# A change to a kernel

A Trainium2 kernel in Tile. Each change is traced through the code before it is run; then its result is given, and at the end why.

## The inputs

From the reference program:

~~~python
D_MODEL = 1024
BATCH = 1
SEQ = 128
DEPTH = 2
DEC_BATCH = 1
DEC_SEQ = 256
PAST_LEN = 128
GRID_W = 64
CHUNK = 128
MLSTM_HEADS = 4
MLSTM_HD = D_MODEL // (2 * MLSTM_HEADS)
MLSTM_W = MLSTM_HEADS * MLSTM_HD
N_GATE_COLS = 4 * MLSTM_HEADS
CONV_W = D_MODEL // 2
CONV_K = 31
CONV_PAD = CONV_K // 2
RET_HEADS = 4
RET_HD = D_MODEL // (2 * RET_HEADS)
RET_W = RET_HEADS * RET_HD
N_BRANCH = 3
FFN_HIDDEN = -(-8 * D_MODEL // (3 * 256)) * 256
ROPE_BASE = 10000.0
LN_EPS = 1e-5
DEEPNORM_ALPHA = (2.0 * DEPTH) ** 0.25
DEEPNORM_BETA = (8.0 * DEPTH) ** -0.25
IN_SIZES = (MLSTM_W, MLSTM_W, MLSTM_W, MLSTM_W, N_GATE_COLS, CONV_W, CONV_W,
            RET_W, RET_W, RET_W, RET_W, N_BRANCH * D_MODEL)
IN_WIDTH = sum(IN_SIZES)
kernel_name = 'hybrid_mlstm_conformer_retention_diffusion_step'
~~~

The reference program's inputs, by name, type and shape:

~~~text
x_prompt: float32 [1, 128, 1024]
x_sample: float32 [1, 256, 1024]
state_mlstm_C: float32 [1, 2, 2, 4, 128, 128]
state_mlstm_n: float32 [1, 2, 2, 4, 128]
state_mlstm_m: float32 [1, 2, 2, 4]
state_ret_S: float32 [1, 2, 2, 4, 128, 128]
c: float32 [1, 1024]
c_ctx: float32 [1024]
ada_w: float32 [2, 1024, 6144]
ada_b: float32 [2, 6144]
in_w: float32 [2, 1024, 8208]
mlstm_gate_b: float32 [2, 4, 4]
mlstm_norm_w: float32 [2, 512]
mlstm_out_w: float32 [2, 512, 1024]
conv_w: float32 [2, 31, 512]
conv_b: float32 [2, 512]
conv_ln_w: float32 [2, 512]
conv_ln_b: float32 [2, 512]
conv_out_w: float32 [2, 512, 1024]
ret_decay: float32 [2, 2, 4]
ret_norm_w: float32 [2, 512]
ret_out_w: float32 [2, 512, 1024]
out_w: float32 [2, 1024, 1024]
ln1_w: float32 [2, 1024]
ln1_b: float32 [2, 1024]
ln2_w: float32 [2, 1024]
ln2_b: float32 [2, 1024]
ffn_w13: float32 [2, 1024, 5632]
ffn_w2: float32 [2, 2816, 1024]
~~~

## The kernel

This version passes the check below. Parts that the changes do not touch are left out, as marked.

~~~python
from contextlib import ExitStack
import numpy as np
import concourse.bass as bass
import concourse.tile as tile
from concourse import mybir
from concourse._compat import with_exitstack
F32 = mybir.dt.float32
F32R = mybir.dt.float32r
AF = mybir.ActivationFunctionType
ALU = mybir.AluOpType
P = 128
D = 1024
KT = 8
T = 384
NT = 3
DEPTH = 2
NH = 4
W = 512
FF = 2816
KF = FF // P
CK = 31
PAD = 15
CW = 399
UW = 429
ALPHA = (2.0 * DEPTH) ** 0.25
KSC = 128.0 ** -0.5
EPS = 1e-5
BIG = 3.0e38
M6 = 11
WRAW = 3
WADA = 1
TAPS1, TAPS2 = 2.0, 4.5
FILL = 0.3
LEADN = 4
AORD = {(0, 0): ((1, 1, 0, 16),), (0, 1): ((0, 1),), (0, 4): ((1, 2, 0, 16),), (0, 5): ((0, 2),),
        (1, 3): ((1, 3, 0, 16),), (1, 5): ((0, 3),)}
URG = 200
AFF = 5
WHI = 5
WLO = 4
NB = {512: 3, 429: 4, T: 6, 256: 4, P: 4}
O_MQ, O_MK, O_MV, O_MO, O_MG = 0, 512, 1024, 1536, 2048
O_CA, O_CG = 2064, 2576
O_RQ, O_RK, O_RV, O_RG, O_GM = 3088, 3600, 4112, 4624, 5136
C_ID, C_SELM, C_UO = 0, 128, 130
C_OL, C_MF, C_MB, C_J = C_UO + 128, C_UO + 384, C_UO + 512, C_UO + 768
C_SEL = C_J + 4
C_DIST = C_SEL + 8
C_COS = C_DIST + T
C_SIN = C_COS + 256
C_S16 = C_SIN + 256
C_W = C_S16 + 16
def const_array():
    f = np.float32
    a = np.zeros((P, C_W), f)
    j = np.arange(P)[:, None]
# ... lines 57 to 83 left out
    for c in range(16):
        a[c, C_S16 + c] = 1
        a[16 + c, C_S16 + c] = 1
    return a
@with_exitstack
def tile_kernel(ctx: ExitStack, tc: tile.TileContext, a: dict, o: list):
    nc = tc.nc
    mm = nc.tensor.matmul
    tr = nc.tensor.transpose
    act = nc.scalar.activation
    tt = nc.vector.tensor_tensor
    ts_ = nc.vector.tensor_scalar
    stt = nc.vector.scalar_tensor_tensor
    y_prompt, y_sample, new_C, new_n, new_m, new_S = o
    ctx.enter_context(nc.allow_non_contiguous_dma(reason="small vectors and strided weight columns"))
    cst = ctx.enter_context(tc.tile_pool(name="cst", bufs=1))
    wp = ctx.enter_context(tc.tile_pool(name="wp", bufs=1))
    big = ctx.enter_context(tc.tile_pool(name="big", bufs=1))
    sm = ctx.enter_context(tc.tile_pool(name="sm", bufs=1))
    pp = ctx.enter_context(tc.tile_pool(name="pp", bufs=8, space=bass.MemoryType.PSUM))
    dr = ctx.enter_context(tc.tile_pool(name="dr", bufs=1, space=bass.MemoryType.DRAM))
    def psum(name="ps"):
        return pp.tile([P, 512], F32, tag="ps", name=name)
    def m6(shape=(P, 4, T), dt=F32, name="m6"):
        return big.tile(list(shape), dt, tag="m6", name=name, bufs=M6)
    def tmp(shape, tag, bufs=2, dt=F32):
        n = 1
        for v in shape[1:]:
            n *= v
        if n in NB and bufs != 1:
            return sm.tile(list(shape), dt, tag=f"w{n}", name=tag, bufs=NB[n])
        return sm.tile(list(shape), dt, tag=tag, name=tag, bufs=bufs)
    threads = []
    fillers = []
    dvq = []
    rate = {"fill": 0.0, "acc": 0.0, "taps": 0.0, "tacc": 0.0}
    def urgent():
        return tc.high_priority(offset=URG)
    def spawn(gen, delay=0):
        th = [delay, gen]
        threads.append(th)
        return th
    def step(th):
        try:
            th[0] = next(th[1]) or 0
        except StopIteration:
            threads.remove(th)
    def finish(th):
        while th in threads:
            step(th)
    def fill(n=1):
        for _ in range(min(n, len(fillers))):
            fillers.pop(0)()
    def taps(n):
        for _ in range(min(n, len(dvq))):
            dvq.pop(0)()
    def tick(w=1.0):
        for th in list(threads):
            if th[0] > 0:
                th[0] -= 1
            else:
                step(th)
        rate["acc"] += w * rate["fill"]
        while rate["acc"] >= 1.0:
            rate["acc"] -= 1.0
            fill()
        rate["tacc"] += w * rate["taps"]
        n = int(rate["tacc"])
        rate["tacc"] -= n
        taps(n)
    craw = cst.tile([P, 2, KT], F32, tag="craw", name="craw")
    nc.sync.dma_start(craw[:, 0, :], a["c_ctx"].rearrange("(k p) -> p k", p=P))
    nc.sync.dma_start(craw[:, 1, :], a["c"].rearrange("o (k p) -> p (o k)", p=P))
    cc = cst.tile([P, C_W], F32, tag="cc", name="cc")
    nc.sync.dma_start(cc[:, 0:C_UO], a["consts"][:, 0:C_UO])
    ident = cc[:, C_ID:C_ID + P]
    selm = cc[:, C_SELM:C_SELM + 2]
    UO = cc[:, C_UO:C_UO + P]
    OL = cc[:, C_OL:C_OL + 256]
    MF = cc[:, C_MF:C_MF + 256]
    MB = cc[:, C_MB:C_MB + 256]
    jcol = [cc[:, C_J + i:C_J + i + 1] for i in range(4)]
    dist = cc[:, C_DIST:C_DIST + T]
    cosE = cc[:, C_COS:C_COS + 256]
    sinE = cc[:, C_SIN:C_SIN + 256]
    sel16 = cc[0:32, C_S16:C_S16 + 16]
    x = [cst.tile([P, D], F32, tag=f"x{t}", name=f"x{t}") for t in range(NT)]
    cs = cst.tile([P, KT, 32], F32, tag="cs", name="cs")
    nc.vector.memset(cs, 0.0)
    for m in range(2):
        act(cs[:, :, m], craw[:, m, :], AF.Silu)
    half = cst.tile([P, 4], F32, tag="half", name="half")
    nc.gpsimd.memset(half, -0.5)
    def split(hi, lo, src):
        nc.scalar.copy(hi, src)
        tt(lo, src, hi.bitcast(F32), op=ALU.subtract)
    def wraw(src, nk=4):
        raw = wp.tile([P, 4, 512], F32, tag="wraw", name="wraw", bufs=WRAW)[:, 0:nk, :]
        nc.sync.dma_start(raw, src.rearrange("(k p) f -> p k f", p=P))
        return raw
    def whl(shape, *srcs):
        hi = wp.tile(shape, F32R, tag="whi", name="whi", bufs=WHI)
        lo = wp.tile(shape, F32R, tag="wlo", name="wlo", bufs=WLO)
        k = 0
        for src in srcs:
            n = src.shape[1]
            split(hi[:, k:k + n, :], lo[:, k:k + n, :], src)
            k += n
        return hi, lo
    def wrows(src, nk):
        out = []
        for k0 in range(0, nk, 4):
            n = min(4, nk - k0)
            raw = wraw(src[k0 * P:(k0 + n) * P, :], n)
            for k in range(0, n, 2):
                hi, lo = whl([P, 2, 512], raw[:, k:k + 2, :])
                out += [(hi[:, i, :], lo[:, i, :]) for i in range(2)]
        return out
    def wcols(src, nk, ncols):
        cw = 1024 // nk
        for c0 in range(0, ncols, 512):
            n = min(512, ncols - c0)
            raws = []
            for k in range(0, nk, 4):
                raw = wp.tile([P, 4, n], F32, tag="wraw", name="wraw", bufs=WRAW)
                nc.sync.dma_start(raw, src[k * P:(k + 4) * P, c0:c0 + n].rearrange("(k p) f -> p k f", p=P))
                raws.append(raw)
            for q0 in range(0, n, 2 * cw):
                parts = [whl([P, nk, cw], *[r[:, :, q:q + cw] for r in raws]) for q in range(q0, min(n, q0 + 2 * cw), cw)]
                for hi, lo in parts:
                    for j in range(0, cw, P):
                        yield [(hi[:, k, j:j + P], lo[:, k, j:j + P]) for k in range(nk)]
    def accum(out, pairs, first=True, last=True):
        n = len(pairs)
        for i, ((sh, sl), (vh, vl)) in enumerate(pairs):
            mm(out, sh, vh, start=(first and i == 0), stop=False)
            mm(out, sh, vl, start=False, stop=False)
            mm(out, sl, vh, start=False, stop=(last and i == n - 1))
    class Act:
        def __init__(self, nk, name):
            self.t = [(m6(dt=F32R, name=name + "h"), m6(dt=F32R, name=name + "l")) for _ in range((nk + 3) // 4)]
        def part(self, k, s=slice(0, T)):
            h, l_ = self.t[k // 4]
            return h[:, k % 4, s], l_[:, k % 4, s]
        def put(self, k, src):
            split(*self.part(k), src)
        def put4(self, q, t, src):
            s = slice(t * P, (t + 1) * P)
            h, l_ = self.t[q]
            split(h[:, :, s], l_[:, :, s], src)
    def colsA(src, ncols, ha, nk, evac, first=0):
        for j, w in enumerate(wcols(src, nk, ncols)):
            ps = psum()
            accum(ps[:, 0:T], [(w[k], ha.part(k)) for k in range(nk)])
            evac(ps[:, 0:T], first + j)
            tick(nk / KT)
    def tokB(ha, w, t, mid=None):
        ps = psum()
        s = slice(t * P, (t + 1) * P)
        pairs = [(ha.part(k, s), w[k]) for k in range(len(w))]
        if mid is None:
            accum(ps, pairs)
        else:
            n = len(w) * LEADN // 8
            accum(ps, pairs[:n], True, False)
            mid()
            accum(ps, pairs[n:], False, True)
        return ps
    def make_hT(ha, t, S, B):
        m = 0 if t == 0 else 1
        for q in range(2):
            ps = psum()
            for j in range(4):
                f = 4 * q + j
                tr(ps[:, j * P:(j + 1) * P], x[t][:, f * P:(f + 1) * P], ident)
            with urgent():
                hf = tmp((P, 4, P), "hf")
                for j in range(4):
                    f = 4 * q + j
                    act(hf[:, j, :], ps[:, j * P:(j + 1) * P], AF.Identity,
                        bias=B[:, f, m:m + 1], scale=S[:, f, m:m + 1])
                h, l_ = ha.t[q]
                s = slice(t * P, (t + 1) * P)
                nc.vector.tensor_copy(h[:, :, s], hf)
                tt(l_[:, :, s], hf, h[:, :, s].bitcast(F32), op=ALU.subtract)
    def rstd(out, var, shape):
        ve = tmp(shape, "rs_ve")
        ts_(ve, var, EPS, None, op0=ALU.add)
        nc.gpsimd.tensor_tensor(out, ve, half[:, 0:shape[1]], op=ALU.pow)
    def log_sigmoid(out, src, n):
        ab = tmp(n, "ls_ab", 1)
# ... lines 275 to 277 left out
        mn = tmp(n, "ls_mn", 1)
        ts_(mn, src, 0.0, None, op0=ALU.min)
        d = tmp(n, "ls_d", 1)
        ts_(d, e, 2.0, None, op0=ALU.add)
        r = tmp(n, "ls_r", 1)
        nc.vector.reciprocal(r, d)
        s = tmp(n, "ls_s", 1)
        tt(s, e, r, op=ALU.mult)
        s2 = tmp(n, "ls_s2", 1)
        tt(s2, s, s, op=ALU.mult)
        p = tmp(n, "ls_p0", 1)
        ts_(p, s2, 1.0 / 17.0, None, op0=ALU.mult)
        for i in range(7, 0, -1):
            q = tmp(n, f"ls_p{i % 2}", 1)
            stt(q, p, 1.0 / (2 * i + 1), s2, op0=ALU.add, op1=ALU.mult)
            p = q
        q = tmp(n, "ls_q", 1)
        stt(q, p, 1.0, s, op0=ALU.add, op1=ALU.mult)
        stt(out, q, -2.0, mn, op0=ALU.mult, op1=ALU.add)
    modT = [cst.tile([P, 3, 16, 2], F32, tag=f"modT{l}", name=f"modT{l}") for l in range(DEPTH)]
    gdr = [[[dr.tile([1, D], F32, tag=f"g{l}{s}{m}", name=f"g{l}{s}{m}") for m in range(2)] for s in range(2)]
           for l in range(DEPTH)]
    def mrows():
        rows = sm.tile([P, 512], F32, tag="mrows", name="mrows", bufs=1)
        nc.gpsimd.memset(rows, 0.0)
        return rows
    def ada_steps(l, b):
        st = {}
        def one(k):
            def go():
                if k == 0:
                    st["ps"] = psum("adaps")
                    rows = st["rows"] = mrows()
                    for m in range(2):
                        nc.sync.dma_start(rows[m::32],
                                          a["ada_b"][l, b * 2048:(b + 1) * 2048].rearrange("(g n) -> g n", n=512))
                wt = wp.tile([P, 2048], F32, tag="wada", name="wada", bufs=WADA)
                nc.sync.dma_start(wt, a["ada_w"][l, k * P:(k + 1) * P, b * 2048:(b + 1) * 2048])
                for g in range(4):
                    mm(st["ps"][32 * g:32 * g + 32, :], cs[:, k, :], wt[:, 512 * g:512 * g + 512],
                       start=(k == 0), stop=(k == KT - 1))
                if k == KT - 1:
                    rows = st["rows"]
                    tt(rows, st["ps"], rows, op=ALU.add)
                    if b > 0:
                        g0 = 0 if b == 1 else 2
                        for m in range(2):
                            for g in range(2):
                                r = 32 * (g0 + g) + m
                                nc.gpsimd.dma_start(gdr[l][b - 1][m][0:1, g * 512:(g + 1) * 512], rows[r:r + 1, :])
            return go
        def fin():
            ps = psum()
            for q in range(4):
                tr(ps[:, q * P:(q + 1) * P], st["rows"][:, q * P:(q + 1) * P], ident)
            nc.vector.tensor_copy(
                modT[l][:, b, :, :].rearrange("p (g q) m -> p q g m", q=4),
                ps.rearrange("p (q g r) -> p q g r", q=4, r=32)[:, :, :, 0:2])
        return [one(k) for k in range(KT)] + [fin]
    def mod_affine(shift, scale, w, b):
        S = tmp((P, KT, 2), "modS")
        ts_(S, scale, 1.0, None, op0=ALU.add)
        B = tmp((P, KT, 2), "modB")
        for m in range(2):
            tt(B[:, :, m], S[:, :, m], b, op=ALU.mult)
            tt(B[:, :, m], B[:, :, m], shift[:, :, m], op=ALU.add)
            tt(S[:, :, m], S[:, :, m], w, op=ALU.mult)
        return S, B
    def ln_consts(l, s):
        srcs = [gdr[l][s][m][0:1, :] for m in range(2)] + [a[f"ln{s + 1}_{nm}"][l:l + 1, :] for nm in ("w", "b")]
        tiles = [m6((P, 3, 512), name="lnc") for _ in range(3)]
        got = []
        for i in range(8):
            g = tiles[i // 3][:, i % 3, :]
            hf = i % 2
            nc.sync.dma_start(g, srcs[i // 2][:, hf * 512:(hf + 1) * 512].to_broadcast([P, 512]))
            got.append(g)
        return {(k, hf): got[2 * k + hf] for k in range(4) for hf in range(2)}
    bns = {}
    def resid(t, hf, ps, lc, first, stats):
        s = slice(hf * 512, (hf + 1) * 512)
        g = tmp((P, 512), "gmix")
        tt(g, ps, lc[0 if t == 0 else 1, hf], op=ALU.mult)
        if first:
            stt(x[t][:, s], x[t][:, s], ALPHA, g, op0=ALU.mult, op1=ALU.add)
        else:
            tt(x[t][:, s], x[t][:, s], g, op=ALU.add)
        if stats:
            if hf == 0:
                bns[t] = tmp((P, 2, 6), f"bn{t}", 1)
            nc.vector.bn_stats(bns[t][:, hf, :], x[t][:, s])
    def norm(t, lc=None):
        mv = tmp((P, 2), "mv")
        nc.vector.bn_aggr(mv, bns.pop(t))
        rs = tmp((P, 1), "rs")
        rstd(rs, mv[:, 1:2], (P, 1))
        for hf in range(2):
            v = x[t][:, hf * 512:(hf + 1) * 512]
            if lc is None:
                ts_(v, v, mv[:, 0:1], rs, op0=ALU.subtract, op1=ALU.mult)
            else:
                stt(v, v, mv[:, 0:1], lc[2, hf], op0=ALU.subtract, op1=ALU.mult)
                stt(v, v, rs, lc[3, hf], op0=ALU.mult, op1=ALU.add)
    def affines(lc):
        for t in range(NT):
            for hf in range(2):
                v = x[t][:, hf * 512:(hf + 1) * 512]
                tc.keep_in_program_order(tt(v, v, lc[2, hf], op=ALU.mult))
                tt(v, v, lc[3, hf], op=ALU.add)
                yield 0
    def proj(src, w, lc, first, final=False, after=None):
        nk = w.shape[0] // P
        late = []
        for hf in range(2):
            wl = wrows(w[:, hf * 512:(hf + 1) * 512], nk)
            for t in range(NT):
                ps = tokB(src, wl, t)
                if final and hf == 1:
                    with urgent():
                        resid(t, hf, ps, lc, first, final)
                        norm(t, lc if after is None else None)
                else:
                    resid(t, hf, ps, lc, first, final)
                if final and hf == 1:
                    if after is None:
                        put_out(t)
                    else:
                        late.append(t)
                        if len(late) > 1:
                            after(late.pop(0))
                tick()
        return lambda: [after(t) for t in late]
    def put_out(t):
        for hf in range(2):
            s = slice(hf * 512, (hf + 1) * 512)
            if t == 0:
                nc.sync.dma_start(y_prompt[0, :, s], x[0][:, s])
            else:
                nc.sync.dma_start(y_sample[0, (t - 1) * P:t * P, s], x[t][:, s])
    def pv(l, v, n):
        return pvec[:, l, v:v + n]
    def put_v(dst, e):
        return lambda ps, t: nc.scalar.copy(dst[:, t, :, 0:e], ps.rearrange("p (h e) -> p h e", e=e))
    def alloc_v():
        v1 = sm.tile([P, NT, NH, 129], F32, tag="v1", name="v1", bufs=1)
        nc.gpsimd.memset(v1[:, :, :, 128:129], 1.0)
        return v1
    def mixing(l, ha, v1, rv):
        inw = a["in_w"][l]
        C0 = sm.tile([P, 2, NH, 129], F32, tag="st", name="C0", bufs=1)
# ... lines 428 to 441 left out
        R = tmp((P, T), "R", 1)
        RM = tmp((P, T), "RM", 1, F32R)
# ... lines 444 to 446 left out
        def gates(ps):
            GG = m6((P, NT, 3, P), name="GG")
# ... lines 449 to 455 left out
            with urgent():
                nc.vector.tensor_copy(natG, pt[:, 0:48].rearrange("p (t c) -> p t c", c=16))
                gv = natG.rearrange("p t (d g h) -> p t d g h", d=2, g=2)
                X = tmp((P, NT, 2, NH), "X", 1)
# ... lines 460 to 497 left out
        def scores(kT, qT, h):
            b1, b2 = psum("sc1"), psum("sc2")
            mm(b1[:, 0:P], kT[:, h, 0:P], qT[:, h, 0:P], start=True, stop=True)
            mm(b1[:, P:T], kT[:, h, P:256], qT[:, h, P:T], start=True, stop=True)
            mm(b2[:, 0:256], kT[:, h, 256:T], qT[:, h, P:T], start=True, stop=True)
            return b1, b2
        def knat(kT):
            ps = psum()
            for h in range(NH):
                tr(ps[:, h * P:(h + 1) * P], kT[:, h, 0:P], ident)
            kn = sm.tile([P, NH, P], F32, tag="kn", name="kn", bufs=1)
            nc.scalar.copy(kn, ps.rearrange("p (h e) -> p h e", e=P))
            return kn
        def headnorm(src, dst, h):
            mvv = tmp((P, NT, 2), "hmv")
            for t in range(NT):
                bn = tmp((P, 6), "hbn")
                nc.vector.bn_stats(bn, src[t])
                nc.vector.bn_aggr(mvv[:, t, :], bn)
            rs = tmp((P, NT), "hrs")
            rstd(rs, mvv[:, :, 1], (P, NT))
            nb = tmp((P, NT), "hnb")
            stt(nb, mvv[:, :, 0], -1.0, rs, op0=ALU.mult, op1=ALU.mult)
            for t in range(NT):
                act(dst[:, t, h, :], src[t], AF.Identity, bias=nb[:, t:t + 1], scale=rs[:, t:t + 1])
# ... lines 523 to 596 left out
        def rheads():
            hcN = m6((P, NT, NH, P), name="hcN")
            hc.append(hcN)
            S0 = sm.tile([P, 2, NH, P], F32, tag="st", name="S0", bufs=1)
# ... lines 601 to 612 left out
            for h in range(NH):
# ... lines 614 to 642 left out
                ob = psum("rvo")
                mm(ob[:, 0:P], pa[:, 0:P], rv[:, 0, h, :], start=True, stop=True)
                for i in range(2):
                    s = slice(P + i * P, 256 + i * P)
                    mm(ob[:, s], pa[:, P + i * P:256 + i * P], rv[:, 1, h, :], start=True, stop=False)
                    mm(ob[:, s], pb[:, i * P:(i + 1) * P], rv[:, 2, h, :], start=False, stop=False)
                    mm(ob[:, s], qx[0][:, i * P:(i + 1) * P], S0[:, 0, h, :], start=False, stop=False)
                    mm(ob[:, s], qx[1][:, i * P:(i + 1) * P], S0[:, 1, h, :], start=False, stop=True)
                sn = psum("snew")
                for d in range(2):
                    mm(sn[:, d * P:(d + 1) * P], kws[d], rv[:, 0, h, :], start=True, stop=True)
                cns = tmp((P, 2, P), "cns", 1)
                nc.scalar.copy(cns, sn[:, 0:256].rearrange("p (d e) -> p d e", e=P))
                nc.gpsimd.dma_start(new_S[0, l, :, h].rearrange("d p e -> p d e"), cns)
                headnorm([ob[:, t * P:(t + 1) * P] for t in range(NT)], hcN, h)
        def roped(dst, sc):
            def go(ps, j):
                xs = tmp((P, T), "ropex")
                act(xs[:, P:T], ps[:, P:T], AF.Copy, scale=sc)
                act(dst[:, j, 0:P], ps[:, 0:P], AF.Copy, scale=sc)
                sh = tmp((P, 256), "ropes")
                nc.vector.stream_shuffle(sh, xs[:, P:T], [i ^ 1 for i in range(32)])
                tt(sh, sh, sinE, op=ALU.mult)
                tt(dst[:, j, P:T], xs[:, P:T], cosE, op=ALU.mult)
                tt(dst[:, j, P:T], dst[:, j, P:T], sh, op=ALU.add)
            return go
        def put_sig(ps, j):
            act(xc[:, j, :], ps, AF.Sigmoid)
        def put_u(ps, j):
            s_ = xc[:, j, :]
            u = tmp((P, UW), "u")
            nc.gpsimd.memset(u, 0.0)
            tt(u[:, PAD:PAD + P], ps[:, 0:P], s_[:, 0:P], op=ALU.mult)
            tt(u[:, 2 * PAD + P:2 * PAD + T], ps[:, P:T], s_[:, P:T], op=ALU.mult)
            st = {}
            def tap(k):
                def go():
                    wk = cwt[:, l, 4 * k + j:4 * k + j + 1]
                    if k == 0:
                        st["a"] = tmp((P, UW), "cacc")
                        ts_(st["a"][:, 0:CW], u[:, 0:CW], wk, pv(l, V_CB + j, 1), op0=ALU.mult, op1=ALU.add)
                    elif k < CK - 1:
                        ac = st["a"][:, 0:CW]
                        tc.keep_in_program_order(stt(ac, u[:, k:k + CW], wk, ac, op0=ALU.mult, op1=ALU.add))
                    else:
                        for o0, o1, n in ((0, 0, P), (P, P + PAD, 256)):
                            stt(xc[:, j, o0:o0 + n], u[:, k + o1:k + o1 + n], wk, st["a"][:, o1:o1 + n],
                                op0=ALU.mult, op1=ALU.add)
                return go
            dvq.extend(tap(k) for k in range(CK))
        def put_mo(ps, j):
            act(moT[:, j, :], ps, AF.Sigmoid)
        def put_rg(ps, j):
            s_ = tmp((P, T), "sig")
            act(s_, ps, AF.Sigmoid)
            tt(rgT[:, j, :], ps, s_, op=ALU.mult)
        def gated(src, gT, vec, A_):
            for h in range(NH):
                ps = psum()
                for t in range(NT):
                    tr(ps[:, t * P:(t + 1) * P], src[:, t, h, :], ident)
                f = tmp((P, T), "gf")
                stt(f, ps[:, 0:T], pv(l, vec + h, 1), gT[:, h, :], op0=ALU.mult, op1=ALU.mult)
                A_.put(h, f)
                yield 0
        wg = tmp((P, KT, 16), "wg")
        nc.sync.dma_start(wg, inw[:, O_MG:O_MG + 16].rearrange("(k p) f -> p k f", p=P))
        wgr = tmp((P, KT, 32), "wgr", 2, F32R)
        split(wgr[:, :, 0:16], wgr[:, :, 16:32], wg)
        ps = psum()
        for k in range(KT):
            for i in range(2):
                mm(ps[0:32, 0:T], wgr[:, k, :], ha.part(k)[i], start=(k == 0 and i == 0), stop=(k == KT - 1 and i == 1))
        thG = spawn(gates(ps[0:32, 0:T]))
        tick()
        mqT, mkT = m6(name="mqT"), m6(name="mkT")
        colsA(inw[:, O_MQ:O_MQ + W], W, ha, KT, lambda p_, j: nc.scalar.copy(mqT[:, j, :], p_))
        colsA(inw[:, O_MK:O_MK + W], W, ha, KT, lambda p_, j: act(mkT[:, j, :], p_, AF.Copy, scale=KSC))
        finish(thG)
        haN = m6((P, NT, NH, P), name="haN")
        rqT, rkT = m6(name="rqT"), m6(name="rkT")
        hc = []
        def heads():
            yield from mheads()
            yield from rheads()
        thH = spawn(heads())
        colsA(inw[:, O_RQ:O_RQ + W], W, ha, KT, roped(rqT, 1.0))
        colsA(inw[:, O_RK:O_RK + W], W, ha, KT, roped(rkT, KSC))
        xc = m6((P, NH, T), name="xc")
        rate["taps"] = TAPS1
        colsA(inw[:, O_CG:O_CG + W], W, ha, KT, put_sig)
        colsA(inw[:, O_CA:O_CA + W], W, ha, KT, put_u)
        moT = m6(name="moT")
        colsA(inw[:, O_MO:O_MO + W], W, ha, KT, put_mo)
        hA = Act(4, "hA")
        thA = spawn(gated(haN, moT, V_MN, hA))
        rgT = m6(name="rgT")
        colsA(inw[:, O_RG:O_RG + W], W, ha, KT, put_rg)
        finish(thA)
        finish(thH)
        rate["taps"] = TAPS2
        hC = Act(4, "hC")
        thC = spawn(gated(hc[0], rgT, V_RN, hC))
        mg = [m6(name="mg0"), m6(name="mg1")]
        def branch(br, ow, src, first, ready):
            for c0 in range(0, D, 512):
                g0 = O_GM + br * D + c0
                sg = []
                def put_g(p_, j):
                    s_ = tmp((P, T), "sig")
                    act(s_, p_, AF.Sigmoid)
                    sg.append(s_)
                def put_y(p_, j):
                    f = c0 // P + j
                    dst = mg[f // 4][:, f % 4, :]
                    if first:
                        tt(dst, p_, sg[j], op=ALU.mult)
                    else:
                        tt(sg[j], p_, sg[j], op=ALU.mult)
                        tt(dst, dst, sg[j], op=ALU.add)
                colsA(inw[:, g0:g0 + 512], 512, ha, KT, put_g)
                ready()
                colsA(a[ow][l][:, c0:c0 + 512], 512, src, 4, put_y)
        def conv_norm():
            taps(1000)
            xn = m6((P, NT, 512), name="xn")
            for t in range(NT):
                ps = psum()
                for j in range(NH):
                    tr(ps[:, j * P:(j + 1) * P], xc[:, j, t * P:(t + 1) * P], ident)
                bn = tmp((P, 6), "hbn")
                nc.vector.bn_stats(bn, ps)
                mv = tmp((P, 2), "mv")
                nc.vector.bn_aggr(mv, bn)
                rs = tmp((P, 1), "rs")
                rstd(rs, mv[:, 1:2], (P, 1))
                ts_(xn[:, t, :], ps, mv[:, 0:1], rs, op0=ALU.subtract, op1=ALU.mult)
            yield 1
            for j in range(NH):
                ps = psum()
                for t in range(NT):
                    tr(ps[:, t * P:(t + 1) * P], xn[:, t, j * P:(j + 1) * P], ident)
                f = tmp((P, T), "gf")
                act(f, ps[:, 0:T], AF.Silu, scale=pv(l, V_CLW + j, 1), bias=pv(l, V_CLB + j, 1))
                hB.put(j, f)
        branch(0, "mlstm_out_w", hA, True, lambda: None)
        finish(thC)
        branch(2, "ret_out_w", hC, False, lambda: None)
        hB = Act(4, "hB")
        thB = spawn(conv_norm())
        branch(1, "conv_out_w", hB, False, lambda: finish(thB))
        rate["taps"] = 0
        mA = Act(8, "mA")
        for f in range(KT):
            mA.put(f, mg[f // 4][:, f % 4, :])
        return mA
    def ffn_in(l, h2, k0, n, lead=None):
        fA = Act(n, "fA")
        w = a["ffn_w13"][l]
        c0 = k0 * P
        if lead is not None:
            sgB = []
            wl = wrows(w[:, FF + c0:FF + c0 + 512], KT)
            for t in range(NT):
                ps = tokB(h2, wl, t, lead if t == NT - 2 else None)
                s_ = tmp((P, 512), "sgB")
                act(s_, ps, AF.Silu)
                sgB.append(s_)
                tick()
            wl = wrows(w[:, c0:c0 + 512], KT)
            def turn(t):
                ps = psum()
                for j in range(4):
                    tr(ps[:, j * P:(j + 1) * P], sgB[t][:, j * P:(j + 1) * P], ident)
                fA.put4(0, t, ps.rearrange("p (j c) -> p j c", c=P))
            for t in range(NT):
                ps = tokB(h2, wl, t)
                tt(sgB[t], ps, sgB[t], op=ALU.mult)
                if t:
                    turn(t - 1)
                tick()
            late = [lambda: turn(NT - 1)]
            c0 += 512
        else:
            late = []
        for c1 in range(c0, (k0 + n) * P, 256):
            sg = {}
            def put_g(ps, j):
                sg[j] = tmp((P, T), "sig")
                act(sg[j], ps, AF.Silu)
            def put_a(ps, j):
                f = tmp((P, T), "gf")
                tt(f, ps, sg[j], op=ALU.mult)
                fA.put(j, f)
            colsA(w[:, FF + c1:FF + c1 + 256], 256, h2, KT, put_g, c1 // P - k0)
            for f in late:
                f()
            late = []
            colsA(w[:, c1:c1 + 256], 256, h2, KT, put_a, c1 // P - k0)
        return fA
    ha = Act(KT, "h1")
    inw = a["in_w"][0]
    S = tmp((P, KT, 2), "modS")
    B = tmp((P, KT, 2), "modB")
    v1 = alloc_v()
    def ada_load(q):
        tiles = [m6((P, 6, 256), name="adaq") for _ in range(3)]
# ... lines 850 to 854 left out
        rows = tiles[2][:, 4:6, :].rearrange("p a n -> p (a n)")
# ... lines 856 to 865 left out
    for f in range(KT):
        ps = psum()
# ... lines 868 to 872 left out
        else:
            nc.vector.tensor_copy(dst, ps[:, 0:T])
    def ada_part(q, u0, u1, st={}):
        tiles, rows = aq[q]
        if u0 == 0:
            st["ps"] = psum("adaps")
        ps = st["ps"]
        for u in range(u0, u1):
            s, k = divmod(u, 8)
            g = k % 4
            mm(ps[32 * g:32 * g + 32, s * 256:(s + 1) * 256], cs[:, k, :], tiles[u // 6][:, u % 6, :],
               start=(k < 4), stop=(k >= 4))
        if u1 == 16:
            tt(rows, ps, rows, op=ALU.add)
    def ada_mod(q):
        rows = aq[q][1]
        pm = psum("modps")
        for i in range(4):
            mm(pm[:, 2 * i:2 * i + 2], rows[:, i * P:(i + 1) * P], selm, start=True, stop=True)
        nc.vector.tensor_copy(B[:, 2 * q:2 * q + 2, :].rearrange("p f m -> p (f m)"), pm[:, 0:4])
        ts_(S[:, 2 * q:2 * q + 2, :].rearrange("p f m -> p (f m)"), pm[:, 4:8], 1.0, None, op0=ALU.add)
        for f in (2 * q, 2 * q + 1):
            hf = tmp((P, T), "hfs")
            src = xT[f // 4][:, f % 4, :]
            for m, s in ((0, slice(0, P)), (1, slice(P, T))):
                act(hf[:, s], src[:, s], AF.Identity, bias=B[:, f, m:m + 1], scale=S[:, f, m:m + 1])
            h, l_ = ha.part(f)
            nc.vector.tensor_copy(h, hf)
            tt(l_, hf, h.bitcast(F32), op=ALU.subtract)
    ada_part(0, 0, 16)
# ... lines 903 to 905 left out
    def load_v(h):
        for i, off in enumerate((O_MV, O_RV)):
            raws[h, i] = wraw(inw[h * 512:h * 512 + 512, off:off + 512])
    for q in range(4):
        if q == 0:
# ... lines 911 to 917 left out
        for i in range(2):
            k0 = (2 * q) % 4
            hi, lo = whl([P, 2, 512], raws[q // 2, i][:, k0:k0 + 2, :])
            for t in range(NT):
                if q == 0:
                    vacc[i, t] = psum("vacc")
                accum(vacc[i, t], [(ha.part(2 * q + k, slice(t * P, (t + 1) * P)), (hi[:, k, :], lo[:, k, :]))
                                   for k in range(2)], q == 0, q == 3)
                for fn, *args in AORD.get((q, n), ()):
                    (ada_part if fn else ada_mod)(*args)
                n += 1
    rv = m6((P, NT, NH, P), name="rv")
    for i, dst in enumerate((v1, rv)):
        for t in range(NT):
            put_v(dst, P)(vacc[i, t], t)
    nc.sync.dma_start(cc[:, C_UO:C_W], a["consts"][:, C_UO:C_W])
    sel = cst.tile([P, 8], F32R, tag="sel", name="sel")
    nc.scalar.copy(sel, cc[:, C_SEL:C_SEL + 8])
    rd = cst.tile([P, 16], F32, tag="rd", name="rd")
    nc.sync.dma_start(rd, a["ret_decay"].rearrange("l d h -> (l d h)").partition_broadcast(P))
    lg = cst.tile([P, 16], F32, tag="lg", name="lg")
    pvec = cst.tile([P, DEPTH, P], F32, tag="pvec", name="pvec")
    cwt = cst.tile([P, DEPTH, P], F32, tag="cwt", name="cwt")
    V_MN, V_CB, V_CLW, V_CLB, V_RN, V_L1W, V_L1B, V_L2W, V_L2B = 0, 4, 8, 12, 16, 20, 28, 36, 44
    def vectors():
        log_sigmoid(lg, rd, (P, 16))
        for l in range(DEPTH):
            vr = tmp((P, P), "vr")
            nc.gpsimd.memset(vr, 0.0)
            for r0, nm, n in ((V_MN, "mlstm_norm_w", 4), (V_CB, "conv_b", 4), (V_CLW, "conv_ln_w", 4),
                              (V_CLB, "conv_ln_b", 4), (V_RN, "ret_norm_w", 4), (V_L1W, "ln1_w", 8),
                              (V_L1B, "ln1_b", 8), (V_L2W, "ln2_w", 8), (V_L2B, "ln2_b", 8)):
                nc.sync.dma_start(vr[r0:r0 + n, :], a[nm][l].rearrange("(n p) -> n p", p=P))
            cr = tmp((P, P), "vr")
            nc.gpsimd.memset(cr, 0.0)
            nc.sync.dma_start(cr[0:124, :], a["conv_w"][l].rearrange("k (n p) -> (k n) p", p=P))
            yield 1
            ps = psum()
            tr(ps[:, 0:P], vr, ident)
            tr(ps[:, P:256], cr, ident)
            nc.vector.tensor_copy(pvec[:, l, :], ps[:, 0:P])
            nc.vector.tensor_copy(cwt[:, l, :], ps[:, P:256])
    spawn(vectors())
    fillers += ada_steps(0, 1) + ada_steps(0, 2) + ada_steps(1, 0) + ada_steps(1, 1) + ada_steps(1, 2)
    rate["fill"] = FILL
    aff = []
    for l in range(DEPTH):
        mA = mixing(l, ha, v1, rv)
        while l == 0 and len(fillers) > 27:
            fill()
        while aff:
            finish(aff.pop())
        S2, B2 = mod_affine(modT[l][:, 1, 8:16, :], modT[l][:, 2, 0:8, :], pv(l, V_L1W, 8), pv(l, V_L1B, 8))
        h2 = Act(KT, "h2")
        lc = ln_consts(l, 0)
        def after1(t):
            make_hT(h2, t, S2, B2)
            if t == NT - 1:
                aff.append(spawn(affines(lc), AFF))
        lead = proj(mA, a["out_w"][l], lc, True, True, after1)
        lc2 = None
        for k0, n in ((0, 8), (8, 6), (14, 8)):
            fA = ffn_in(l, h2, k0, n, lead if k0 == 0 else None)
            if lc2 is None:
                lc2 = ln_consts(l, 1)
            w2 = a["ffn_w2"][l, k0 * P:(k0 + n) * P, :]
            while aff:
                finish(aff.pop())
            if k0 + n < KF:
                proj(fA, w2, lc2, k0 == 0)
            elif l + 1 < DEPTH:
                while len(fillers) > 18:
                    fill()
                S1, B1 = mod_affine(modT[l + 1][:, 0, 0:8, :], modT[l + 1][:, 0, 8:16, :],
                                    pv(l, V_L2W, 8), pv(l, V_L2B, 8))
                ha = Act(KT, "h1")
                def after2(t):
                    make_hT(ha, t, S1, B1)
                    if t == NT - 1:
                        aff.append(spawn(affines(lc2), AFF))
                lead2 = proj(fA, w2, lc2, False, True, after2)
                v1 = alloc_v()
                rv = m6((P, NT, NH, P), name="rv")
                for off, dst in ((O_MV, v1), (O_RV, rv)):
                    wl = wrows(a["in_w"][l + 1][:, off:off + 512], KT)
                    for t in range(NT):
                        put_v(dst, P)(tokB(ha, wl, t, lead2 if t == NT - 2 and off == O_MV else None), t)
                        tick()
            else:
                proj(fA, w2, lc2, False, True)
_INS = ['x_prompt', 'x_sample', 'state_mlstm_C', 'state_mlstm_n', 'state_mlstm_m', 'state_ret_S', 'c', 'c_ctx',
        'ada_w', 'ada_b', 'in_w', 'mlstm_gate_b', 'mlstm_norm_w', 'mlstm_out_w', 'conv_w', 'conv_b', 'conv_ln_w',
        'conv_ln_b', 'conv_out_w', 'ret_decay', 'ret_norm_w', 'ret_out_w', 'out_w', 'ln1_w', 'ln1_b', 'ln2_w',
        'ln2_b', 'ffn_w13', 'ffn_w2']
_OUTS = [(1, 128, 1024), (1, 256, 1024), (1, 2, 2, 4, 128, 128), (1, 2, 2, 4, 128), (1, 2, 2, 4), (1, 2, 2, 4, 128, 128)]
def kernel(**inputs):
    import concourse.bacc as _bacc
# ... lines 1015 to 1017 left out
    for name in _INS:
        v = np.ascontiguousarray(inputs[name])
        arrays[f"in_{name}_dram"] = v
        args[name] = nc.dram_tensor(f"in_{name}_dram", v.shape, mybir.dt.from_np(v.dtype), kind="ExternalInput").ap()
    v = const_array()
    arrays["consts_dram"] = v
    args["consts"] = nc.dram_tensor("consts_dram", v.shape, F32, kind="ExternalInput").ap()
    outs = [nc.dram_tensor(f"out_{i}_dram", s, F32, kind="ExternalOutput").ap() for i, s in enumerate(_OUTS)]
    with tile.TileContext(nc) as tc:
        tile_kernel(tc, args, outs)
    r = _run(nc, [arrays], core_ids=[0])
    return tuple(r.results[0][f"out_{i}_dram"] for i in range(len(_OUTS)))
~~~

## The check

Each version is built for the chip and then run in the instruction-level simulator with its race detector on. The run must end, and the outputs must be finite and agree with the reference within bounds. A version can fail by a data race, a semaphore race, a deadlock, NaN or inf, wrong values, a read of memory that it has not written, or a refusal by the build. The simulator fills memory that was never written with NaN and refuses most reads of bytes that still belong to an earlier tile. Tile gives a tile its slot at its first write; tiles of one tag take their slots in the order in which the code first writes them, while other ready work may be reordered; a deadlock over slots is found when the kernel is built.

## Change 1, to the kernel above

~~~diff
--- before.py
+++ after.py
@@ -28,7 +28,8 @@
 BIG = 3.0e38
 M6 = 11
 WRAW = 3
-WADA = 1
+WADA = 2
+ADV = 0.7
 TAPS1, TAPS2 = 2.0, 4.5
 FILL = 0.3
 LEADN = 4
@@ -116,7 +117,8 @@
     threads = []
     fillers = []
     dvq = []
-    rate = {"fill": 0.0, "acc": 0.0, "taps": 0.0, "tacc": 0.0}
+    adq = []
+    rate = {"fill": 0.0, "acc": 0.0, "taps": 0.0, "tacc": 0.0, "ada": 0.0, "aacc": 0.0}
     def urgent():
         return tc.high_priority(offset=URG)
     def spawn(gen, delay=0):
@@ -151,6 +153,11 @@
         n = int(rate["tacc"])
         rate["tacc"] -= n
         taps(n)
+        rate["aacc"] += w * rate["ada"]
+        while rate["aacc"] >= 1.0:
+            rate["aacc"] -= 1.0
+            if adq:
+                adq.pop(0)()
     craw = cst.tile([P, 2, KT], F32, tag="craw", name="craw")
     nc.sync.dma_start(craw[:, 0, :], a["c_ctx"].rearrange("(k p) -> p k", p=P))
     nc.sync.dma_start(craw[:, 1, :], a["c"].rearrange("o (k p) -> p (o k)", p=P))
@@ -172,6 +179,10 @@
     nc.vector.memset(cs, 0.0)
     for m in range(2):
         act(cs[:, :, m], craw[:, m, :], AF.Silu)
+    one2 = cst.tile([P, 2, 32], F32, tag="one2", name="one2")
+    nc.vector.memset(one2, 0.0)
+    for m in range(2):
+        nc.vector.memset(one2[:, m, m:m + 1], 1.0)
     half = cst.tile([P, 4], F32, tag="half", name="half")
     nc.gpsimd.memset(half, -0.5)
     def split(hi, lo, src):
@@ -311,11 +322,14 @@
                     for m in range(2):
                         nc.sync.dma_start(rows[m::32],
                                           a["ada_b"][l, b * 2048:(b + 1) * 2048].rearrange("(g n) -> g n", n=512))
-                wt = wp.tile([P, 2048], F32, tag="wada", name="wada", bufs=WADA)
-                nc.sync.dma_start(wt, a["ada_w"][l, k * P:(k + 1) * P, b * 2048:(b + 1) * 2048])
+                wts = []
+                for i in range(2):
+                    wt = wp.tile([P, 1024], F32, tag="wada", name="wada", bufs=WADA)
+                    c0 = b * 2048 + i * 1024
+                    nc.sync.dma_start(wt, a["ada_w"][l, k * P:(k + 1) * P, c0:c0 + 1024])
+                    wts += [wt[:, 0:512], wt[:, 512:1024]]
                 for g in range(4):
-                    mm(st["ps"][32 * g:32 * g + 32, :], cs[:, k, :], wt[:, 512 * g:512 * g + 512],
-                       start=(k == 0), stop=(k == KT - 1))
+                    mm(st["ps"][32 * g:32 * g + 32, :], cs[:, k, :], wts[g], start=(k == 0), stop=(k == KT - 1))
                 if k == KT - 1:
                     rows = st["rows"]
                     tt(rows, st["ps"], rows, op=ALU.add)
@@ -334,6 +348,69 @@
                 modT[l][:, b, :, :].rearrange("p (g q) m -> p q g m", q=4),
                 ps.rearrange("p (q g r) -> p q g r", q=4, r=32)[:, :, :, 0:2])
         return [one(k) for k in range(KT)] + [fin]
+    def ada_vector(l, bs):
+        units = [(b, g, k) for b in bs for g in range(4) for k in range(0, KT, 2)]
+        wts, acc, st = {}, {}, {}
+        def load(i):
+            if i < len(units):
+                b, g, k = units[i]
+                c0 = b * 2048 + g * 512
+                wts[i] = wp.tile([P, 2, 512], F32, tag="wada", name="wadv", bufs=WADA)
+                nc.gpsimd.dma_start(wts[i], a["ada_w"][l, k * P:(k + 2) * P, c0:c0 + 512].rearrange(
+                    "(k p) f -> p k f", p=P))
+        def close(b, g):
+            ac = acc.pop((b, g))
+            if g == 0:
+                st["ps"] = psum("adaps")
+            for m in range(2):
+                for q in range(4):
+                    mm(st["ps"][32 * q:32 * q + 32, g * P:(g + 1) * P], one2[:, m, :], ac[:, m, q * P:(q + 1) * P],
+                       start=(m == 0), stop=(m == 1))
+            if g < 3:
+                return
+            rows = mrows()
+            for m in range(2):
+                nc.sync.dma_start(rows[m::32].rearrange("q (g c) -> q g c", c=P),
+                                  a["ada_b"][l, b * 2048:(b + 1) * 2048].rearrange("(g q c) -> q g c", q=4, c=P))
+            tt(rows, st["ps"], rows, op=ALU.add)
+            if b > 0:
+                g0 = 0 if b == 1 else 2
+                for m in range(2):
+                    for q in range(4):
+                        r = 32 * q + m
+                        nc.gpsimd.dma_start(
+                            gdr[l][b - 1][m].rearrange("o (g q c) -> o q g c", q=4, c=P)[:, q],
+                            rows[r:r + 1, g0 * P:(g0 + 2) * P].rearrange("o (g c) -> o g c", c=P))
+            def fin():
+                ps = psum()
+                for i in range(4):
+                    tr(ps[:, i * P:(i + 1) * P], rows[:, i * P:(i + 1) * P], ident)
+                nc.vector.tensor_copy(
+                    modT[l][:, b, :, :].rearrange("p (g q) m -> p g q m", q=4),
+                    ps.rearrange("p (g q r) -> p g q r", g=4, r=32)[:, :, :, 0:2])
+            adq.insert(2, fin)
+        def one(i):
+            b, g, k = units[i]
+            def go():
+                if i == 0:
+                    load(0)
+                load(i + 1)
+                if k == 0:
+                    acc[b, g] = sm.tile([P, 2, 512], F32, tag=("st", "v1")[g % 2], name="adacc", bufs=1)
+                ac = acc[b, g]
+                wt = wts.pop(i)
+                for kk in range(2):
+                    for m in range(2):
+                        c_ = cs[:, k + kk, m:m + 1]
+                        if k + kk == 0:
+                            ts_(ac[:, m, :], wt[:, kk, :], c_, None, op0=ALU.mult)
+                        else:
+                            stt(ac[:, m, :], wt[:, kk, :], c_, ac[:, m, :], op0=ALU.mult, op1=ALU.add)
+                if k == 2 and i >= 4:
+                    close(*units[i - 4][0:2])
+            return go
+        adq.extend(one(i) for i in range(len(units)))
+        adq.extend([lambda: None, lambda: close(*units[-1][0:2]), lambda: None, lambda: None])
     def mod_affine(shift, scale, w, b):
         S = tmp((P, KT, 2), "modS")
         ts_(S, scale, 1.0, None, op0=ALU.add)
@@ -958,13 +1035,15 @@
             nc.vector.tensor_copy(pvec[:, l, :], ps[:, 0:P])
             nc.vector.tensor_copy(cwt[:, l, :], ps[:, P:256])
     spawn(vectors())
-    fillers += ada_steps(0, 1) + ada_steps(0, 2) + ada_steps(1, 0) + ada_steps(1, 1) + ada_steps(1, 2)
+    fillers += ada_steps(0, 1) + ada_steps(0, 2) + ada_steps(1, 2)
     rate["fill"] = FILL
     aff = []
     for l in range(DEPTH):
         mA = mixing(l, ha, v1, rv)
-        while l == 0 and len(fillers) > 27:
+        while l == 0 and len(fillers) > 9:
             fill()
+        if l == 0:
+            rate["fill"] = 0.0
         while aff:
             finish(aff.pop())
         S2, B2 = mod_affine(modT[l][:, 1, 8:16, :], modT[l][:, 2, 0:8, :], pv(l, V_L1W, 8), pv(l, V_L1B, 8))
@@ -975,9 +1054,13 @@
             if t == NT - 1:
                 aff.append(spawn(affines(lc), AFF))
         lead = proj(mA, a["out_w"][l], lc, True, True, after1)
+        if l == 0:
+            ada_vector(1, (0, 1))
         lc2 = None
         for k0, n in ((0, 8), (8, 6), (14, 8)):
             fA = ffn_in(l, h2, k0, n, lead if k0 == 0 else None)
+            if l == 0:
+                rate["ada"] = ADV
             if lc2 is None:
                 lc2 = ln_consts(l, 1)
             w2 = a["ffn_w2"][l, k0 * P:(k0 + n) * P, :]
@@ -986,8 +1069,9 @@
             if k0 + n < KF:
                 proj(fA, w2, lc2, k0 == 0)
             elif l + 1 < DEPTH:
-                while len(fillers) > 18:
-                    fill()
+                while adq:
+                    adq.pop(0)()
+                rate["fill"] = FILL
                 S1, B1 = mod_affine(modT[l + 1][:, 0, 0:8, :], modT[l + 1][:, 0, 8:16, :],
                                     pv(l, V_L2W, 8), pv(l, V_L2B, 8))
                 ha = Act(KT, "h1")
~~~

### Trace

1. Hunks in order.
 - Constants: `WADA` 1 to 2, new `ADV = 0.7`.
 - Queue state: `adq`, `rate["ada"]`, `rate["aacc"]`. `tick` pops `adq`.
 - `one2`, a new `cst` tile [P, 2, 32], zeroed, then two memsets to 1.0.
 - `ada_steps.one`: one 8 KiB `wada` tile becomes two of 4 KiB.
 - `ada_vector`: gpsimd loads into tag `wada`, accumulators in `sm` tags `st` and `v1`, a PSUM tile `adaps`, `mrows()` (tag `mrows`, one slot), writes of `gdr` and `modT`.
 - `fillers`: 45 entries become 27, being (0,1), (0,2), (1,2).
 - Layer 0 after `mixing`: drain to 9 fillers, then fill rate 0.
 - After the `proj` of layer 0: `ada_vector(1, (0, 1))`; rate `ada` is set after the first `ffn_in`.
 - Before layer 1 modulation: drain `adq`, fill rate back to `FILL`.

2. Space. Tag `wada` was 1 x 2048 x 4 = 8192 B and is 2 x 4096 B now. `wadv` [P, 2, 512] is 4096 B. `adacc` is 4096 B, against `st` at 2*4*129*4 = 4128 B and `v1` at 3*4*129*4 = 6192 B, so neither tag grows. Only `one2` adds 256 B. The total cannot be formed from the printed lines, and the growth is small.

3. `ada_steps.one`. `wts` gets halves 0:512 and 512:1024 of tile i=0, then of i=1. `wts[g]` is therefore columns b*2048 + g*512, as before. Two slots hold both tiles at once, and the four matmuls read both. This closes.

4. Index algebra of `close`. `one2[:, m, :]` has its one in column m, so the output row is 32q+m and it sums `ac[:, m, q*P + c]` over partitions. Row 32q+m, column g*P+c therefore holds value g*512 + q*128 + c. The bias view `"(g q c) -> q g c"` lands on the same positions, as does the `gdr` view, with g0 = 0 for b=1. `fin` transposes group g, so column 32q+m of block g goes to modT chunk 4g+q. The values agree.

5. Do the PSUM starts in `close` destroy earlier groups? Groups g=0..3 go into one bank at disjoint columns, each opened with start and closed before the next. The Trainium skill's PSUM page says `first_mm` clears bits and not data, and only over the quadrants written. Finished columns keep their data. m=0 followed by m=1 accumulates on the same quadrant and columns, with nothing starting between them in that quadrant. Closed.

6. Accumulator slots. There are 2*4*4 = 32 units. Unit 0 writes acc(0,0) in `st`, unit 4 acc(0,1) in `v1`. Unit 5 (k=2) closes units[1] = (0,0) before unit 8 needs `st`. Unit 9 closes (0,1) before unit 12 needs `v1`. Unit 17 closes units[13] = (0,3), unit 20 then takes `v1`, and unit 21 closes (1,0). Unit 29 closes (1,2). The tail closes (1,3), and its `insert(2, fin)` appends after the two remaining empty entries, so the drain reaches it. The last old `v1` and `st` users belong to `mixing(0)`; `alloc_v()` for layer 1 comes after the drain. These tags are ordered.

7. The `wada` tag within `ada_vector`: at unit i, `load(i + 1)` is written while tile i is still to be read, giving two tiles for two slots. Tile i+1 takes the slot of tile i-1, whose readers are already emitted. Closed. Engines: the memsets, `ts_` and `stt` work on SBUF, and the DMAs move data between SBUF and DRAM; no GpSimd or DMA operand is in PSUM.

8. Tag `mrows` has one slot and now two users: `ada_steps` and `close` at g == 3. The question is whether an `ada_steps` block can be half done when `ada_vector` asks for `mrows`. The guard is `while l == 0 and len(fillers) > 9`, which only lowers the count to 9; it does not ensure that exactly 9 remain. The pops inside `mixing(0)` must be counted.

9. Tick weight in `mixing(0)`:
 - After `thG = spawn(...)`, `tick()`: 1.
 - Eight `colsA` calls with nk = 8 (MQ, MK, RQ, RK, CG, CA, MO, RG), four columns each, weight 1: 32.
 - Each branch has two c0 trips. Each trip has four gate columns at weight 1 and four output columns at 4/8 = 0.5, so 6 per trip and 12 per branch. Three branches: 36.
 The sum is 69. `rate["fill"] = FILL` is set before the loop, with `acc` at 0. 69 * 0.3 = 20.7, so 20 fillers are popped. The twentieth falls at weight 66.7, well clear of rounding. `finish` calls `step` and never `tick`, so threads add nothing in the printed code; `gates`, `mheads` and `rheads` are partly left out.

10. Position after 20 pops. Each `ada_steps` list has 9 entries. Pops 1-9 finish (0,1), 10-18 finish (0,2), and 19 and 20 are `one(0)` and `one(1)` of (1,2). 27 - 20 = 7 remain. `len(fillers) > 9` is false at once. `one(0)` has already run `st["ps"] = psum("adaps")` and `rows = st["rows"] = mrows()`. Those rows are still to be used by `tt(rows, st["ps"], rows, op=ALU.add)` at k = 7, by the `gdr` DMAs and by `fin`.
 In the kernel before the change the same 20 pops left 25 of 45, and the next block simply went on in list order, so each `mrows` was finished before the next was taken.

11. Afterwards `rate["fill"] = 0.0` stops the fillers. They resume only at `rate["fill"] = FILL`, after `while adq: adq.pop(0)()`. All 32 units, both closes at g == 3 and both `fin`s are thus emitted before filler `one(2)` of (1,2).

12. Unit 17 runs `close(0, 3)`: `rows = mrows()`, whose first write is `nc.gpsimd.memset(rows, 0.0)`. Call this tile R2 and the filler's tile R1. R2 needs the only `mrows` slot, so it waits for every accessor of R1, including R1's `fin`.

13. Could the scheduler pull R1's remaining work ahead and free it? R1's `fin` writes a tile of PSUM tag `ps`, which in code order comes after the `ps` tile of R2's `fin`. Tiles of one tag are first written in code order, and that earlier tile's first write is `tr(..., rows[...], ident)`, which reads R2. So R2 waits for R1's release, R1's release waits for R1's `fin`, and that waits behind the PSUM tile of R2's `fin`, which waits for R2. The cycle holds under any priority, and extra free PSUM banks do not break it.

14. Remaining places. `gdr[1][0]` is written in `close` and read by layer 1's `ln_consts` much later, through a tracked DRAM tile. `modT[1][:, 0]` is written by `fin` in the drain before `mod_affine` reads it. The unfinished filler PSUM tile keeps one of eight banks, which alone would be affordable.

15. Weighing. The arithmetic, PSUM flags, accumulator tags and operands hold. The `mrows` slot cycle is certain on every schedule given 20 pops. Unseen ticks could change this only by supplying 7 more pops, over 20 units of weight, to finish (1,2). The forecast is that the build finds a slot deadlock on `mrows` before anything is simulated.

Verdict before the run: it deadlocks (chance of passing: 6 in 100).

### Result

The version deadlocked.

~~~text
DeadlockException: Deadlock detected!
Tile mrows_6121 (needed by I-6122, InstMemset from kernel.py::313) is waiting for a slot of tag 'mrows' (without tag= or offset=, a tile's tag is its name) of pool 'sm' (bufs=1); all of that tag's slots are held by mrows_4016.
Tile adacc_6612 (needed by I-6613, InstTensorScalarPtr from kernel.py::406) is waiting for a slot of tag 'st' of pool 'sm' (bufs=1); all of that tag's slots are held by adacc_6075.
Tile wadv_6662 (needed by I-6663, InstDMACopy from kernel.py::359) is waiting for a slot of tag 'wada' of pool 'wp' (bufs=2); all of that tag's slots are held by wadv_6534, wadv_6610.
Tile wraw_6542 (needed by I-6543, InstDMACopy from kernel.py::220) is waiting for a slot of tag 'wraw' (without tag= or offset=, a tile's tag is its name) of pool 'wp' (bufs=3); all of that tag's slots are held by wraw_6454, wraw_6456, wraw_6540.
Tile whi_6544 (needed by I-6546, InstTensorCopy from kernel.py::189) is waiting for a slot of tag 'whi' (without tag= or offset=, a tile's tag is its name) of pool 'wp' (bufs=5); all of that tag's slots are held by whi_6292, whi_6373, whi_6379, whi_6458, whi_6464.
Tile wlo_6465 (needed by I-6467, InstTensorTensor from kernel.py::190) is waiting for a slot of tag 'wlo' (without tag= or offset=, a tile's tag is its name) of pool 'wp' (bufs=4); all of that tag's slots are held by wlo_6293, wlo_6374, wlo_6380, wlo_6459.
If the tiles on a line above must be live at the same time, raise bufs= for their tag or give some of them another tag.
  line 1110, in kernel: with tile.TileContext(nc) as tc:
~~~

## Trying a fix

Steps 8 to 13 found this: mrows_4016 is the half-done (1,2) filler block, mrows_6121 the rows of close(0, 3), whose InstMemset waits. The repair here keeps (1,2) unstarted until adq is drained; queuing it there preserves the intended late placement.

~~~diff
--- before.py
+++ after.py
@@ -1036,10 +1036,10 @@
             nc.vector.tensor_copy(cwt[:, l, :], ps[:, P:256])
     spawn(vectors())
-    fillers += ada_steps(0, 1) + ada_steps(0, 2) + ada_steps(1, 2)
+    fillers += ada_steps(0, 1) + ada_steps(0, 2)
     rate["fill"] = FILL
     aff = []
     for l in range(DEPTH):
         mA = mixing(l, ha, v1, rv)
-        while l == 0 and len(fillers) > 9:
+        while l == 0 and len(fillers) > 0:
             fill()
         if l == 0:
@@ -1072,4 +1072,5 @@
                 while adq:
                     adq.pop(0)()
+                fillers += ada_steps(1, 2)
                 rate["fill"] = FILL
                 S1, B1 = mod_affine(modT[l + 1][:, 0, 0:8, :], modT[l + 1][:, 0, 8:16, :],
~~~

The 20 printed-rate pops exhaust the 18 fillers, so every earlier mrows tile has its fin before close(0, 3). Both vector blocks finish before (1,2) starts. After the drain, 12 ticks and the 69 of mixing(1) give at least 24 pops for 9 entries, so modT and gdr are ready. No storage is added. The remaining risk is an unseen fault in ada_vector that the deadlock hid, in its DMA views or its PSUM groups. Chance of passing: 86 in 100.

The patched version passed the check.

The run confirms that the slot cycle is gone and that nothing it hid fails the check; the patched version was not run on a chip. The patch cures the fault, giving up the overlap of two (1,2) steps with `mixing(0)`. By the printed ticks the new drain guard pops nothing, so it is unproven. Finishing all of (1,2) before `ada_vector` would serve too.

## Why change 1 failed

Tiles of one tag are first written in code order, a rule given under "The check", and a one-slot tag serves its next tile only when every use of the last one is done. A use of the held tile that stands later in code order may still be moved ahead, unless it needs something that is itself behind the waiting tile. Here it does: the PSUM tile of the (1,2) `fin` comes after that of the `fin` of `close(0, 3)`. Placing a block's `fin` in code order ahead of the next `mrows()` avoids this. Before the change one list, popped in order, saw to that: wherever the pops stopped, the same block went on.

On a chip. The build stops while the instructions are being ordered, so no program exists and nothing reaches a chip.

The trace in hindsight. Steps 8 to 13 decided it. Recounted, 69, 20.7, 20 pops and units 17, 21 and 29 hold. In step 9, 66.7 is the weight at which the twentieth pop falls due; the running weight goes from 66 to 67, so the pop is at 67. The cause is untouched. Step 13 names only the PSUM order; the `wada` order blocks the remaining filler loads as well. Step 14 is wrong that `modT[1][:, 0]` is written in the drain. Between the setting of `rate["ada"]` and the drain the printed code has 6 + 12 + 6 + 16 = 40 ticks, about 28 pops at 0.7, and the `fin` of block 0 is the 21st. It is still ahead of `mod_affine`, so the conclusion of the step stands. The count rested on `gates`, `mheads` and `rheads` adding no ticks; the deadlock fits that. The failing build did not test the arithmetic of steps 4 and 5, but the patched version keeps those lines and passes.

To carry over. When queued work is split over two queues that share a one-slot tag, count the pops up to the switch. If a block is left open with the slot held, check that none of its remaining steps waits for anything behind the other queue's use of that slot. A guard such as `len(fillers) > 9` bounds the count only from above.
